# A change to a kernel

A Trainium2 kernel in raw Bass. Each change is traced through the code before it is run; then its result is given, and at the end why.

## The inputs

From the reference program:

~~~python
D_MODEL = 1024
BATCH = 1
SEQ = 256
DEPTH = 1
DEC_BATCH = 1
DEC_SEQ = 64
PAST_LEN = 256
CHUNK = 64
QBLOCK = 128
RMS_EPS = 1e-6
SSM_GROUPS = 32
SSM_GROUP_CH = 16
SSM_WIDTH = SSM_GROUPS * SSM_GROUP_CH
SSM_STATE = 64
DT_MIN = 0.001
DT_MAX = 0.1
MLA_HEADS = 8
QK_NOPE = 64
QK_ROPE = 32
QK_HEAD = QK_NOPE + QK_ROPE
V_HEAD = 64
Q_LORA = 384
KV_LORA = 256
ROPE_BASE = 10000.0
MLA_WIDTH = MLA_HEADS * V_HEAD
MEM_TOKENS = 256
MEM_HEADS = 4
MEM_HEAD = 128
MEM_WIDTH = MEM_HEADS * MEM_HEAD
N_BRANCHES = 3
IN_WIDTH = SSM_WIDTH + Q_LORA + KV_LORA + QK_ROPE + MEM_WIDTH + N_BRANCHES * D_MODEL
N_EXPERT_GROUPS = 4
EXPERTS_PER_GROUP = 8
N_EXPERTS = N_EXPERT_GROUPS * EXPERTS_PER_GROUP
TOP_K_IN_GROUP = 2
EXPERT_FF = 256
kernel_name = "hybrid_s5_mla_memxattn_hiermoe_stream_step"
~~~

The reference program's inputs, by name, type and shape:

~~~text
x_prompt: float32 [1, 256, 1024]
x_sample: float32 [1, 64, 1024]
cache_mla_ckv: float32 [1, 1, 256, 256]
cache_mla_kpe: float32 [1, 1, 256, 32]
cache_ssm_re: float32 [1, 1, 32, 64]
cache_ssm_im: float32 [1, 1, 32, 64]
cache_mem_k: float32 [1, 1, 256, 4, 128]
cache_mem_v: float32 [1, 1, 256, 4, 128]
mem_prompt: float32 [1, 256, 1024]
g_attn: float32 [1, 1024]
w_in: float32 [1, 1024, 4768]
ssm_a_re: float32 [1, 32, 64]
ssm_a_im: float32 [1, 32, 64]
ssm_log_dt: float32 [1, 32]
ssm_b_re: float32 [1, 32, 64, 16]
ssm_b_im: float32 [1, 32, 64, 16]
ssm_c_re: float32 [1, 32, 16, 64]
ssm_c_im: float32 [1, 32, 16, 64]
ssm_d: float32 [1, 512]
w_glu: float32 [1, 512, 2048]
g_qlat: float32 [1, 384]
w_uq: float32 [1, 384, 768]
g_kvlat: float32 [1, 256]
w_ukv: float32 [1, 256, 1024]
g_qn: float32 [1, 96]
g_kn: float32 [1, 96]
w_o_mla: float32 [1, 512, 1024]
g_mem: float32 [1, 1024]
w_mem_kv: float32 [1, 1024, 1024]
g_mqn: float32 [1, 128]
g_mkn: float32 [1, 128]
w_o_mem: float32 [1, 512, 1024]
w_out: float32 [1, 1024, 1024]
g_ffn: float32 [1, 1024]
w_rg: float32 [1, 1024, 4]
b_rg: float32 [1, 4]
w_re: float32 [1, 1024, 32]
b_re: float32 [1, 4, 8]
w_e1: float32 [1, 32, 1024, 256]
w_e3: float32 [1, 32, 1024, 256]
w_e2: float32 [1, 32, 256, 1024]
~~~

## The kernel

This version passes the check below. Parts that the changes do not touch are left out, as marked.

~~~python
import math
from contextlib import ExitStack
import numpy as np
import concourse.bass as bass
from concourse import mybir
F32 = mybir.dt.float32
I32 = mybir.dt.int32
ALU = mybir.AluOpType
ACT = mybir.ActivationFunctionType
AX = mybir.AxisListType
D = 1024
KD = D // 128
SEQ, DEC, PAST, MEMT = 256, 64, 256, 256
TOK = SEQ + DEC
TILES = [(0, 128), (128, 128), (256, 64)]
NT = len(TILES)
# ... lines 17 to 27 left out
NE, FF = NG * EPG, 256
B = 32
PAIRS, TEAM = NE // 2, 128 // B
TEAMS = NE // TEAM
# ... lines 32 to 36 left out
UPS, DOWNS = 7, 6
# ... lines 38 to 44 left out
def layout(parts):
    at, out = 0, {}
# ... lines 47 to 102 left out
KQ_UNITS = [("k", j, half) for j in range(5) for half in (0, 1)] + [("q", t, half) for t in range(NT) for half in (0, 1)]
# ... lines 104 to 131 left out
def middle():
# ... lines 133 to 232 left out
    put("last_y")
# ... lines 234 to 243 left out
LAST_WOUT = [("wout", 2, 0), ("wout", 2, 1), ("wout", 0, 2)]
SUMS = [(2, (0, 1)), (0, (0,)), (0, (1,)), (1, (0,)), (1, (1,))]
ADDS = sum(len(cs) for _, cs in SUMS)
# ... lines 247 to 255 stand in the diff
def emptier(unit):
    if unit[0] in ("mem", "mla"):
        return {"S": "act", "PT": "act", "O": "dve", "OT": "act"}[unit[1]]
    return "dve" if unit[0].startswith("out") else "act"
def units_in_order():
    out = [(("xT", t, g), ("dve", "act")[g]) for t in range(NT) for g in range(2)]
    out += [(("u", 0), "act"), ("par", "act")] + [(("u", m), "act") for m in range(1, 4)]
# ... lines 263 to 270 left out
UNIT_NO = {k: n for n, (k, _) in enumerate(UNITS)}
def last_use():
# ... lines 273 to 276 left out
    for g, (d0, nd) in enumerate(DGROUPS):
# ... lines 278 to 280 left out
    for g, (d0, nd) in enumerate(OGROUPS):
# ... lines 282 to 287 left out
NORM_NO = {k: n for n, k in enumerate(NORMS)}
NORM_WIDTH = {"x": D, "m": D, "ql": QL, "ck": KVL, "qm": MD, "mk": MD, "kq": QK, "f": D}
NORM_HEADS = {"x": 1, "m": 1, "ql": 1, "ck": 1, "qm": MH, "mk": MH, "kq": 4, "f": 1}
def norm_rows(key):
# ... lines 292 to 294 left out
    if kind == "kq":
        what, j, _ = KQ_UNITS[n]
        return KEYS[j][1] if what == "k" else TILES[j][1]
    return TILES[n][1]
class Steps:
    def __init__(self, eng, own):
        self.eng, self.own, self.count = eng, own, {}
    def mark(self, ins, sem=None, by=1):
        sem = self.own if sem is None else sem
        ins.then_inc(sem, by)
        self.count[sem] = self.count.get(sem, 0) + by
# ... lines 306 to 309 left out
def build(nc, a, o, scratch):
    ctx = ExitStack()
    with ctx:
# ... lines 313 to 325 left out
        (X,), _ = place(at0, ("X", [128, NT, D]))
        (cst, halves), at2 = place(at1, ("cst", [128, NCONST]), ("halves", [128, 4]))
        (sums, rstd, means), at3 = place(at2, ("sums", [128, len(NORMS), 4]), ("rstd", [128, len(NORMS), 4]), ("means", [128, len(NORMS), 4]))
        (hid, hidT, WG, tmp, rid_ov), _ = place(at2, ("hid", [128, 2, 128]), ("hidT", [128, 2, 128]), ("WG", [128, TOK]), ("tmp", [128, NT, 128]),
                                          ("rid_ov", [128, 2, NT]))
# ... lines 331 to 336 left out
        (gateB, turnt), turnt_end = place(at4, ("gateB", [128, KD, TOK]), ("turnt", [128, 2, 2, SEQ // 2]))
        (tab1, gx), gx_end = place(at3, ("tab1", [128, 2, TOK]), ("gx", [128, KD]))
        assert turnt_end <= at5 and gx_end <= at4
        (h2,), _ = place(at4, ("h2", [128, NT, D]))
        (qlat, ckv), at6 = place(at5, ("qlat", [128, NT, QL]), ("ckv", [128, 5, KVL + ROPE]))
        (gateA,), _ = place(at5, ("gateA", [128, KD, TOK]))
# ... lines 343 to 345 left out
        (yT,), _ = place(at5 + size([128, 2, D // 2]), ("yT", [128, KD, 128]))
        (yb, xg, S, Sg, xT), at_routes = place(at5, ("yb", [128, 2, D // 2]), ("xg", [128, D]), ("S", [128, NT, 128]), ("Sg", [128, NT, 128]),
# ... lines 348 to 357 left out
        (junk,), junk_end = place(at7, ("junk", [128, D], mybir.dt.bfloat16))
        (rs, ridg, ovf, ovi), routes_end = place(at_routes, ("rs", [128, 24, NT]), ("ridg", [128, 2, NT, TEAMS]), ("ovf", [1, 2, OV_TEAMS * TEAM]),
# ... lines 360 to 362 left out
        (mk, mv, qmem, mem, memT), at9 = place(at8, *memory, ("mem", [128, 2, D]), ("memT", [128, KD, MEMT]))
        at9 = at8 + 38912
        (mkT, qmT), _ = place(at8 + 22528, ("mkT", [128, 2, MH, MEMT]), ("qmT", [128, MH, TOK]))
        (ckT, qlT, V, kT), _ = place(at8, ("ckT", [128, 2, 576]), ("qlT", [128, 3, TOK]), ("V", [128, 5, 512]), ("kT", [128, H, 576]))
# ... lines 367 to 370 left out
        (trig, wB, wC, rotA, rotB, hS, tab0), at12 = place(
            at11, ("trig", [128, 2, GP, BASE]), ("wB", [128, 2, 4, 128]), ("wC", [128, 2, 4, 128]),
            ("rotA", [128, 2, TOK]), ("rotB", [128, 2, TOK]), ("hS", [128, 4, 2, TOK]), ("tab0", [128, 2, TOK]))
        tabs = (tab0, tab1)
        (finrow,), _ = place(at11, ("finrow", [GP, 4, 128]))
        (hT, oTmem, oTmla), at13 = place(at12, ("hT", [128, KD, TOK]), ("oTmem", [128, 4, TOK]), ("oTmla", [128, 4, TOK]))
        (gsmall,), _ = place(at12 + size(hT.shape) + size(oTmem.shape), ("gsmall", [128, QL + KVL + 2 * QK + 2 * MD]))
        late = max(at13, at8 + 4 * 16384 + 5 * 8192)
# ... lines 379 to 384 stand in the diff
        def crossed(t):
            return (crossed0, crossed1)[t // 2][:, t % 2, :]
        (s5raw, dtraw), _ = place(late + 10240, ("s5raw", [GP, 5, 128]), ("dtraw", [GP, 2]))
        E13, E2 = [None] * UPS, [None] * DOWNS
        at = at8
        for kind, n in (("up", 0), ("up", 1), ("down", 0), ("down", 1), ("up", 2), ("up", 3), ("down", 2), ("down", 3), ("down", 4)):
            if kind == "up":
                (E13[n],), at = place(at, (f"E13_{n}", [128, 2, KD, FF]))
            else:
                (E2[n],), at = place(at, (f"E2_{n}", [128, 2, D]))
        (E2[5], E13[4], E13[5], E13[6]), at15 = place(late, ("E2_5", [128, 2, D]), *[(f"E13_{n}", [128, 2, KD, FF]) for n in (4, 5, 6)])
        PS = ctx.enter_context(nc.psum_tensor("PS", [128, 8, 512], F32))
        BU, YB, FIRST_ROWS = 5, 7, 5
        LAST_RANKS = len(UNITS) % RING
        def const(name, rows_=128):
            x, y = CONST[name] if name in CONST else EARLY[name]
            return (cst if name in CONST else early)[0:rows_, x:y]
        ident = const("ident")
# ... lines 403 to 408 left out
        names = """x0_loaded x1_loaded x2_loaded x_again gx_loaded params_loaded ident_loaded const_loaded early_loaded warm_ready gains_loaded mem_loaded s5_loaded cache_loaded
            gffn_loaded router_loaded psum_full emptied_act emptied_dve sums_ready rstd_ready h_ready mem_ready
            s5_raw_ready s5_scaled s5_mag_ready s5_reduced s5_sin_ready s5_den s5_rden s5_padded s5_angles s5_trig turn_tables
            bu_full bu_free h_state y_full y_skipped y_square y_inner y_tanh z_ready finals_copied finals_full
            finals_out ql_ready ck_ready qm_ready mk_ready scores_max kq_ready gcol_ready gcol_loaded merged h2_ready
# ... lines 414 to 420 stand in the diff
        down_loaded = [sem(f"down_loaded{i}") for i in range(DOWNS)]
        def bank(key):
            return PS[:, UNIT_NO[key] % RING, :]
# ... lines 424 to 431 left out
        def chunk_source(name):
# ... lines 433 to 447 left out
            if name.startswith("gate"):
                c = C_GATE + D * {"A": BRANCH_A, "B": BRANCH_B, "C": BRANCH_C}[name[4]] + 128 * d0
# ... lines 450 to 453 left out
            if name.startswith("glu"):
                w = a["w_glu"][0].rearrange("(k p) n -> p k n", p=128)
                n = 128 * nd
                return [(dst[:, :, 0:n], w[:, :, 128 * d0:128 * d0 + n]),
                        (dst[:, :, n:2 * n], w[:, :, D + 128 * d0:D + 128 * d0 + n])]
# ... lines 459 to 469 left out
        def _(sp):
            st = Steps(sp, None)
            stored = []
            def store(dst, src):
                stored.append(st.mark(sp.dma_start(dst, src), s["stored"], 16))
# ... lines 475 to 500 left out
            for n, name in enumerate(("ssm_b_re", "ssm_b_im")):
# ... lines 502 to 504 left out
            for n, name in enumerate(("ssm_c_re", "ssm_c_im")):
# ... lines 506 to 510 left out
            for n, name in enumerate(("g_kn", "g_qn")):
# ... lines 512 to 523 left out
            for t in range(2):
                sp.wait_ge(s["mk_ready"], t + 1)
                sp.wait_ge(*emptied_at(UNIT_NO["mv1", t]))
                store(o["mem_k"][128 * t:128 * t + 128, :], mk[:, 0, t, :])
                store(o["mem_v"][128 * t:128 * t + 128, :], mv[:, 0, t, :])
            for n in range(CHUNK_NO["gateC0"], CHUNK_NO["uq"] + 1):
                load_chunk(n)
            for t, (f, n) in enumerate(TILES):
                sp.wait_ge(s["ck_ready"], t + 1)
                j = KEY_OF_TILE[t]
                store(o["ckv_p"][f:f + n, :] if t < 2 else o["ckv_s"], ckv[0:n, j, 0:KVL])
                store(o["kpe_p"][f:f + n, :] if t < 2 else o["kpe_s"], ckv[0:n, j, KVL:])
# ... lines 536 to 538 left out
            for t, (f, n) in enumerate(TILES):
                sp.dma_start(X[0:n, t, :], xp[f:f + n, :] if t < 2 else xs).then_inc(s["x_again"], 16)
            sp.wait_ge(s["h_state"], GP)
            sp.dma_start(grow[:], a["g_ffn"][0].partition_broadcast(128)).then_inc(s["gffn_loaded"], 16)
            sp.wait_ge(s["finals_out"], 1)
# ... lines 544 to 550 stand in the diff
                for j0, j1 in ((0, 2),) if e < NE - 1 else ((0, 1), (1, 2)):
                    sp.dma_start(E2[e % DOWNS][:, j0:j1, :], e2_src[:, e, j0:j1, :])                        .then_inc(down_loaded[e % DOWNS] if j0 == 0 else s["last_down_loaded"], 16)
            def done(key):
# ... lines 554 to 562 left out
            load_up(0)
            load_down(0)
            load_chunk(CHUNK_NO["glu1"])
            load_up(1)
            load_down(1)
            load_chunk(CHUNK_NO["glu2"])
            st.after(stored[-1])
            load_up(2)
            load_up(3)
            load_chunk(CHUNK_NO["wout0"])
            done(("outB", KD - 1))
            load_down(2)
            load_chunk(CHUNK_NO["wout1"])
            load_chunk(CHUNK_NO["wout2"])
            load_down(3)
            load_down(4)
            sp.wait_ge(s["merged"], KD)
            load_down(5)
            done(LAST_WOUT[NT - 1])
# ... lines 582 to 595 stand in the diff
                sp.wait_ge(s["y_mm"], PAIRS)
                with sp.Fori(0, OV_TEAMS) as i:
                    sp.wait_ge(s["ov_done"], i + 1)
                    for b in range(TEAM):
                        e = sp.value_load(ovi[0:1, bass.ds(TEAM * i + b, 1)], min_val=0, max_val=NE - 1)
                        for n in range(2):
                            sp.dma_start(E13[b][:, n, :, :], e13_src[n][:, bass.ds(e, 1), :, :].rearrange("p e k n -> p (e k) n"))\
# ... lines 603 to 614 stand in the diff
            mm = nc.tensor.matmul
            def begin(key):
                n = UNIT_NO[key]
# ... lines 618 to 628 left out
            def warmed(times):
                for _ in range(times):
                    mm(PS[:, YB, 0:256], wB[:, 0, 0, :], wB[:, 0, 1:3, :], start=True, stop=True)
# ... lines 632 to 634 left out
            for t, (f, n) in enumerate(TILES):
                for g in range(2):
                    pe.wait_ge(s["h_ready"], 2 * t + g + 1)
                    out = begin(("xT", t, g))
                    for k in range(4):
                        ins = nc.tensor.transpose(out[:, k * n:k * n + n], Hn[0:n, t, 4 * g + k::KD], ident[0:n, 0:n])
                    end(ins)
                    warmed(((0, 2), (0, 1), (1, 2))[t][g])
            def feature_major(key, w, cols, rhs, kt):
                out = begin(key)
                for k in range(kt):
                    ins = mm(out[:, 0:TOK], w[:, k, cols:cols + 128], rhs[:, k, :], start=(k == 0), stop=(k == kt - 1))
                end(ins)
            def token_major(key, w, c0, cols, lhs, f, n, kt, blocks=None):
                out = begin(key)
                for k in range(kt):
                    if blocks is not None:
                        pe.wait_ge(blocks, k + 1)
                    for r, part in column_parts(n, cols):
                        ins = mm(out[r:r + n, 0:part.stop - part.start], lhs[:, k, f:f + n], w[:, k, c0 + part.start:c0 + part.stop],
# ... lines 655 to 700 left out
            def s5_turn(q):
# ... lines 702 to 708 left out
                mm(PS[:, BU + 1, 0:TOK], wB[x:x + 32, 1, t, :], crossed(t)[x:x + 32], start=True, stop=True).then_inc(s["bu_full"], 1)
# ... lines 710 to 727 left out
            def attention(kind, units, step, m):
# ... lines 729 to 744 left out
                    if step == "S":
                        for x in range(nh):
                            for c in range(parts):
# ... lines 748 to 750 left out
                                else:
                                    k0 = 0 if t < 2 else 256
# ... lines 753 to 755 left out
                    elif step == "PT":
                        emptied((kind, "S", m))
                        at = 0
# ... lines 759 to 764 left out
                    else:
                        emptied((kind, "PT", m))
                        dv = MD if mem_ else VH
                        for x in range(nh):
                            for b, rows_ in enumerate(kb):
                                for c in range(parts):
                                    h = h0 + nh * c + x
                                    at = 128 * (x * len(kb) + b) + n * c
# ... lines 773 to 796 left out
            def latents_up(m):
                what, j, half = KQ_UNITS[m]
# ... lines 799 to 806 left out
            def heads_transposed(m):
                what, j, half = KQ_UNITS[m]
# ... lines 809 to 867 left out
            def first_ranks():
                pe.wait_ge(s["onehot_ready"], 1)
                pe.wait_ge(s["const_loaded"], 16)
                mm(PS[:, YB, 0:NE], const("upper"), both[:, 0, :], start=True, stop=True).then_inc(s["rank_full"], 1)
            def next_ranks():
                pe.wait_ge(s["onehot_ready"], 2)
                mm(PS[:, YB, NE:2 * NE], const("upper"), both[:, 1, :], start=True, stop=False)
                mm(PS[:, YB, NE:2 * NE], const("ones"), both[:, 0, :], start=False, stop=True).then_inc(s["rank_full"], 1)
                for t in range(NT - 1):
                    mm(PS[:, LAST_RANKS, 0:2 * NE], const("ones"), both[:, t:t + 1, :].broadcast_to([128, 2, NE]), start=(t == 0), stop=False)
            def last_ranks():
                pe.wait_ge(s["onehot_ready"], NT)
                mm(PS[:, LAST_RANKS, 0:NE], const("upper", DEC), both[0:DEC, 2, :], start=False, stop=False)
                mm(PS[:, LAST_RANKS, NE:2 * NE], const("ones", DEC), both[0:DEC, 2, :], start=False, stop=True).then_inc(s["rank_full"], 1)
# ... lines 882 to 930 left out
            def row_transposes(full):
                for k in range(KD):
                    ins = nc.tensor.transpose(PS[:, k // 4, 128 * (k % 4):128 * (k % 4) + 128], xg[:, k::KD], ident)
# ... lines 934 to 938 left out
            def weight_transposes(full):
                for t, (f, n) in enumerate(TILES):
                    ins = nc.tensor.transpose(PS[:, 7, f:f + n], Sg[0:n, t, :], ident[0:n, 0:n])
                ins.then_inc(full, 1)
            def spread(g):
                pe.wait_ge(s["gated"], g + 1)
                if g > 0:
                    pe.wait_ge(s["sum_added"], added_by(len(SUMS) * (g - 1) + 3))
                weight_transposes(s["weights_full"])
            def up(p):
                for e in (2 * p, 2 * p + 1):
                    pe.wait_ge(up_loaded[e % UPS], 32 * (e // UPS + 1))
                pe.wait_ge(s["xt_ready"], 2 * (p // 2) + 1)
                if p >= 2:
                    pe.wait_ge(s["hid_ready"], p - 1)
# ... lines 954 to 961 stand in the diff
                for n, slot in enumerate(slots):
                    for j in range(2):
                        r = 64 * n + B * j
                        ins = mm(PS[r:r + B, 2 + par, 0:FF], xT[:, k, place_ + B * n:place_ + B * n + B],
                                 E13[slot][:, :, k, 128 * j:128 * j + 128], start=(k == 0), stop=(k == KD - 1))
                return ins
            def hid_transpose(p):
                par = p % 2
# ... lines 970 to 972 left out
                nc.tensor.transpose(PS[:, 4, 0:128], hid[:, par, :], ident).then_inc(s["ht_full"], 1)
            def down(p):
                for e in (2 * p, 2 * p + 1):
                    pe.wait_ge(down_loaded[e % DOWNS], 16 * (e // DOWNS + 1))
                pe.wait_ge(s["ht_ready"], p + 1)
# ... lines 978 to 989 stand in the diff
                            ins = mm(PS[r:r + B, 5, :], hidT[:, par, 64 * n + B * j:64 * n + B * j + B],
                                     E2[slot][:, j, 512 * c:512 * c + 512], start=(j == 0), stop=(j == 1))
                return ins
            def sum_products(n):
                t, cs = SUMS[n % len(SUMS)]
                f, rows_ = TILES[t]
                for c in cs:
                    r = 64 * c if len(cs) > 1 else 0
                    ins = mm(PS[r:r + rows_, sum_bank(n), :], WG[:, f:f + rows_], yb[:, c, :], start=True, stop=True)
                return ins
            def add_team(g, ns):
                for n in ns:
                    m = len(SUMS) * g + n
                    if n == 0:
                        pe.wait_ge(s["weights_ready"], g + 1)
                        pe.wait_ge(s["y_dve"], 2 * g + 2)
# ... lines 1006 to 1020 stand in the diff
                    choose(p // 2 + 1)
                hid_transpose(p)
                if p > 0 and p % 2 == 0:
                    add_team(p // 2 - 1, range(3, len(SUMS)))
                elif p % 2 == 1 and p < PAIRS - 1:
# ... lines 1026 to 1035 stand in the diff
                    rows_done(0, s["ov_rows_full"])
                    pe.wait_ge(s["ov_rows_ready"], 2 * i + 2)
                    row_transposes(s["ov_xt_full"])
# ... lines 1039 to 1042 left out
                    for h in range(2):
# ... lines 1044 to 1047 left out
                        nc.tensor.transpose(PS[:, 4, 0:128], hid[:, h, :], ident).then_inc(s["ov_ht_full"], 1)
# ... lines 1049 to 1051 left out
                        down_products([2 * h, 2 * h + 1], h).then_inc(s["ov_y_mm"], 1)
                    pe.wait_ge(s["ov_weights_ready"], i + 1)
                    pe.wait_ge(s["ov_y_dve"], 2 * i + 2)
                    for n in range(len(SUMS)):
                        if n >= 2:
                            pe.wait_ge(s["ov_added"], ADDS * i + added_by(n - 2))
                        sum_products(n).then_inc(s["ov_sum_full"], 1)
        @block.scalar
        def _(act):
            st = Steps(act, s["act_step"])
            fn = nc.scalar.activation
# ... lines 1063 to 1066 left out
            def empty(dst, src, func=ACT.Copy, **kw):
                return st.mark(fn(dst, src, func, **kw), s["emptied_act"])
            def empty_rows(dst, src, n):
                parts = column_parts(n, dst.free_size())
                return [st.mark(fn(dst[:, part], src[r:r + n, 0:part.stop - part.start], ACT.Copy),
                                s["emptied_act"] if part.stop == dst.free_size() else None) for r, part in parts]
            def sumsq(key, srcs, *after):
                n = norm_rows(key)
                st.after(*after)
                for h, src in enumerate(srcs):
# ... lines 1077 to 1097 left out
            def s5_functions():
                act.wait_ge(s["s5_scaled"], 1)
                fn(s5tmp[:, 2, :], s5tmp[:, 0, :], ACT.Exp).then_inc(s["s5_mag_ready"], 1)
                act.wait_ge(s["s5_reduced"], 1)
                fn(s5tmp[:, 5, :], s5tmp[:, 4, :], ACT.Sin).then_inc(s["s5_sin_ready"], 1)
                fn(s5tmp[:, 6, :], s5tmp[:, 4, :], ACT.Sin, scale=0.5).then_inc(s["s5_sin_ready"], 1)
# ... lines 1104 to 1178 left out
            def query_latents(t):
                f, n = TILES[t]
                if t == 0:
                    act.wait_ge(s["stored"], 16 * 10)
# ... lines 1183 to 1186 left out
            def latents_up(m):
                what, j, half = KQ_UNITS[m]
# ... lines 1189 to 1206 left out
            def heads_transposed(m):
                what, j, half = KQ_UNITS[m]
# ... lines 1209 to 1218 left out
            def y_squared(t):
# ... lines 1220 to 1222 left out
                fn(gelu[:, t % 2, :], uT[:, t, :], ACT.Square).then_inc(s["y_square"], 1)
            def y_tanh(t):
                act.wait_ge(s["y_inner"], t + 1)
                fn(gelu[:, t % 2, :], gelu[:, t % 2, :], ACT.Tanh, scale=math.sqrt(2 / math.pi)).then_inc(s["y_tanh"], 1)
            run = {"mkT": memory_keys, "qmT": memory_queries, "qlT": query_latents, "ckT": key_latents, "kq": latents_up,
                   "kqT": heads_transposed, "s5T": s5_operand, "finals": last_states, "z0": y_squared, "z2": y_tanh}
            for kind, *which in MIDDLE:
# ... lines 1230 to 1233 left out
                elif kind.startswith("gate"):
                    if (kind, which[0]) == ("gateA", 0):
                        act.wait_ge(s["stored"], 16 * 10)
                    dst = {"A": gateA, "B": gateB, "C": mergedT}[kind[-1]]
                    empty(dst[:, which[0], :], full((kind, which[0]))[:, 0:TOK], ACT.Tanh, scale=0.5)
                elif kind in CHUNK_NO:
                    projection(kind, *which)
            for d in range(KD):
# ... lines 1242 to 1244 left out
                empty(gsig[:, d % 2, :], src[:, 0:TOK], ACT.Tanh, scale=0.5)
            for t, (f, n) in enumerate(TILES):
                act.wait_ge(*emptied_at(UNIT_NO[LAST_WOUT[t]]))
                sumsq(("f", t), [X[0:n, t, :]])
# ... lines 1249 to 1251 left out
            fn(ex4[:, 1], ex4[:, 0], ACT.Exp).then_inc(s["logits_exp"], 1)
            act.wait_ge(s["logits_in"], 2)
            fn(rs[:, 5, :], rs[:, 4, :], ACT.Exp).then_inc(s["logits_exp"], 1)
            def copies(g, full, dst, ready, *after, banks=0):
                for h in range(2):
# ... lines 1257 to 1259 left out
                    fn(dst[:, 512 * h:512 * h + 512], PS[:, banks + h, :], ACT.Copy).then_inc(ready, 1)
            xT_flat = xT[:].rearrange("p k n -> p (k n)")
            def row_copies(g):
                copies(g, s["rows_full"], xg, s["rows_ready"], *([(s["xt_full"], 2 * g)] if g > 0 else []),
                       banks=0 if g > 0 else FIRST_ROWS)
            def x_copies(g):
                copies(g, s["xt_full"], xT_flat, s["xt_ready"], *([(s["ab_full"], 2 * g)] if g > 0 else []))
            def weight_copy(g):
                act.wait_ge(s["weights_full"], g + 1)
# ... lines 1269 to 1274 stand in the diff
                if p >= 2:
                    act.wait_ge(s["ht_full"], p - 1)
                fn(hid[:, par, :], PS[:, 2 + par, 0:128], ACT.Tanh, scale=0.5).then_inc(s["tanh_ready"], 1)
            def y_copy(p):
# ... lines 1279 to 1285 stand in the diff
                gate(p)
                if p % 2 == 0:
                    weight_copy(p // 2)
                elif p < PAIRS - 1:
                    row_copies(p // 2 + 1)
# ... lines 1291 to 1296 stand in the diff
                    act.wait_ge(s["ov_rows_full"], 2 * i + 2)
                    for h in range(2):
                        fn(xg[:, 512 * h:512 * h + 512], PS[:, h, :], ACT.Copy).then_inc(s["ov_rows_ready"], 1)
                    act.wait_ge(s["ov_xt_full"], 2 * i + 2)
                    for h in range(2):
                        fn(xT_flat[:, 512 * h:512 * h + 512], PS[:, h, :], ACT.Copy).then_inc(s["ov_xt_ready"], 1)
                    act.wait_ge(s["ov_weights_full"], i + 1)
                    fn(WG[:], PS[:, 7, 0:TOK], ACT.Copy).then_inc(s["ov_weights_ready"], 1)
                    for h in range(2):
                        act.wait_ge(s["ov_ab"], 2 * i + h + 1)
                        fn(hid[:, h, :], PS[:, 2 + h, 0:128], ACT.Tanh, scale=0.5).then_inc(s["ov_tanh"], 1)
        @block.vector
        def _(dve):
            st = Steps(dve, s["dve_step"])
# ... lines 1311 to 1321 left out
            def scaled_heads(rows_, key, heads, gain, ready):
                n = norm_rows(key)
                r = norm(key)
                for h in range(heads):
                    ins = V_.scalar_tensor_tensor(rows_[:, h, :], rows_[:, h, :], r[:, h:h + 1], gain[0:n], ALU.mult, ALU.mult)
# ... lines 1327 to 1330 left out
            def x_rows(t, g):
                n = TILES[t][1]
                dst, src = (x[0:n, t, :].rearrange("p (i k) -> p i k", k=KD)[:, :, 4 * g:4 * g + 4] for x in (Hn, X0))
                V_.tensor_scalar(dst, src, norm(("x", t)), None, ALU.mult).then_inc(s["h_ready"], 1)
            def x_copy(t):
                f, n = TILES[t]
                src = full(("xT", t, 0))[:, 0:4 * n].rearrange("p (k n) -> p k n", k=4)
                st.mark(V_.tensor_tensor(hT[:, 0:4, f:f + n], src, gx[:, 0:4, None].broadcast_to([128, 4, n]), ALU.mult), s["emptied_dve"])
            for n, x in enumerate((0.625, -0.375)):
# ... lines 1340 to 1361 left out
            while n < BASE:
# ... lines 1363 to 1365 left out
                c0, s0 = cosT[:, :, 0:n], sinT[:, :, 0:n]
# ... lines 1367 to 1428 left out
            def attention(kind, units, step, m):
# ... lines 1430 to 1437 left out
                if step == "S":
                    src = full((kind, "S", m))[:, 0:nh * nk]
                    heads = src.rearrange("p (h k) -> p h k", h=nh)
                    if kind == "mla" and t < 2:
                        mask = const(f"mask{t}")[0:n, None, :].broadcast_to([n, nh, nk])
                        link(V_.scalar_tensor_tensor(heads, heads, SCALE_MLA, mask, ALU.mult, ALU.add))
                        V_.tensor_reduce(w[:, 0, 0:nh], heads, AX.X, ALU.max, negate=True).then_inc(s["scores_max"], 1)
# ... lines 1445 to 1475 left out
            def heads_up(m):
                what, j, half = KQ_UNITS[m]
# ... lines 1478 to 1670 left out
            st.mark(V_.tensor_tensor(ridg[:], wide(home, TEAMS), const("teams")[:, None, None, :].broadcast_to([128, 2, NT, TEAMS]),
# ... lines 1672 to 1675 left out
            st.mark(V_.tensor_reduce(nb, ncmp[:], AX.X, ALU.add))
            link(V_.tensor_reduce(j2, jcmp[:], AX.X, ALU.add))
# ... lines 1678 to 1686 left out
            link(V_.scalar_tensor_tensor(rid, ex2, float(B), rank2, ALU.mult, ALU.add))
            link(V_.tensor_tensor(ovcmp[:], incl[0:1, None, :].broadcast_to([1, NOV, NE]),
                                  const("iota")[0:1, 0:NOV, None].broadcast_to([1, NOV, NE]), ALU.is_le))
            link(V_.tensor_reduce(ovf[:, 0, 0:NOV], ovcmp[:], AX.X, ALU.add))
# ... lines 1691 to 1695 left out
            link(V_.tensor_reduce(first, filled, AX.X, ALU.add))
            V_.tensor_copy(ovi[:, OV_TEAMS * TEAM:], first).then_inc(s["ov_ready"], 1)
            st.mark(V_.tensor_scalar(rid_ov[:], rid, float(NE * B), None, ALU.subtract))
            dve.sem_inc(s["ov_done"], 1)
            def hidden(p):
                dve.wait_ge(s["tanh_ready"], p + 1)
                hidden_products(p % 2, s["dve_moe"], p, s["hid_ready"])
            def hidden_products(par, half, n, ready):
                h, ab = hid[:, par, :], PS[:, 2 + par, :]
                V_.scalar_tensor_tensor(h, h, 1.0, ab[:, 0:128], ALU.add, ALU.mult).then_inc(half, 1)
                dve.wait_ge(half, n + 1)
                V_.tensor_tensor(h, h, ab[:, 128:256], ALU.mult).then_inc(ready, 1)
            def hid_copy(p):
                par = p % 2
                dve.wait_ge(s["ht_full"], p + 1)
                if p >= 2:
                    dve.wait_ge(s["y_mm"], p - 1)
                V_.tensor_copy(hidT[:, par, :], PS[:, 4, 0:128]).then_inc(s["ht_ready"], 1)
            def y_copy(p):
# ... lines 1715 to 1721 stand in the diff
                dve.wait_ge(s["gated"], g)
                x = ridg[:, :, :, g:g + 1]
                choose(x, range(NT))
                weigh(x)
            def sums_of(n):
                t, cs = SUMS[n % len(SUMS)]
                rows_ = TILES[t][1]
                for c in cs:
                    r = 64 * c if len(cs) > 1 else 0
                    x = X[0:rows_, t, 512 * c:512 * c + 512]
                    yield V_.tensor_tensor(x, x, PS[r:r + rows_, sum_bank(n), :], ALU.add)
            def add_team(g, ns):
                for n in ns:
                    m = len(SUMS) * g + n
                    dve.wait_ge(s["sum_full"], m + 1)
                    for ins in sums_of(m):
                        ins.then_inc(s["sum_added"], 1)
            for p in range(PAIRS):
                if p % 2 == 1 and p < PAIRS - 1:
                    next_team(p // 2 + 1)
                hidden(p)
                if p > 0 and p % 2 == 0:
                    add_team(p // 2 - 1, range(3))
                hid_copy(p)
                if p > 0 and p % 2 == 0:
                    add_team(p // 2 - 1, range(3, len(SUMS)))
# ... lines 1748 to 1756 stand in the diff
                    for t in range(NT):
                        first_places(t, x).then_inc(s["ov_step"], 1)
                    dve.wait_ge(s["ov_step"], OV_STEPS * i + 3)
                    for t in range(NT):
                        all_places(t, x).then_inc(s["ov_chosen"], 1)
                    for k in range(2):
                        for t in range(NT):
                            gated_places(k, t, x).then_inc(s["ov_step"], 1)
                    dve.wait_ge(s["ov_step"], OV_STEPS * i + 9)
                    all_gated().then_inc(s["ov_gated"], 1)
                    V_.tensor_scalar(rid_ov[:], rid_ov[:], 128.0, None, ALU.subtract).then_inc(s["ov_step"], 1)
                    for h in range(2):
                        dve.wait_ge(s["ov_tanh"], 2 * i + h + 1)
                        hidden_products(h, s["ov_half"], 2 * i + h, s["ov_hid"])
                        dve.wait_ge(s["ov_ht_full"], 2 * i + h + 1)
                        V_.tensor_copy(hidT[:, h, :], PS[:, 4, 0:128]).then_inc(s["ov_ht_ready"], 1)
                        dve.wait_ge(s["ov_y_mm"], 2 * i + h + 1)
                        V_.tensor_copy(yb[64 * h:64 * h + 64, 0, :], PS[0:64, 5, :]).then_inc(s["ov_step"], 1)
                        V_.tensor_copy(yb[64 * h:64 * h + 64, 1, :], PS[64:128, 5, :]).then_inc(s["ov_y_dve"], 1)
                    dve.wait_ge(s["ov_step"], OV_STEPS * i + OV_STEPS)
                    dve.wait_ge(s["ov_y_dve"], 2 * i + 2)
                    for n in range(len(SUMS)):
                        dve.wait_ge(s["ov_sum_full"], len(SUMS) * i + n + 1)
                        for ins in sums_of(n):
                            ins.then_inc(s["ov_added"], 1)
                    dve.wait_ge(s["ov_added"], ADDS * i + ADDS)
                    dve.sem_inc(s["ov_done"], 1)
        @block.gpsimd
        def _(pool):
            st = Steps(pool, s["pool_step"])
# ... lines 1787 to 1789 left out
            def norms(first, last):
                for n in range(first, last):
                    key = NORMS[n]
                    rows_, heads = norm_rows(key), NORM_HEADS[key[0]]
                    pool.wait_ge(s["sums_ready"], n + 1)
                    link(g_.tensor_scalar(means[0:rows_, n, 0:heads], sums[0:rows_, n, 0:heads], 1.0 / NORM_WIDTH[key[0]], EPS, ALU.mult, ALU.add))
                    g_.tensor_tensor(rstd[0:rows_, n, 0:heads], means[0:rows_, n, 0:heads], halves[0:rows_, 0:heads], ALU.pow)\
# ... lines 1797 to 1801 left out
            pool.wait_ge(*emptied_at(UNIT_NO["par"]))
# ... lines 1803 to 1809 left out
            c1 = 6.28125
# ... lines 1811 to 1853 left out
            def turn_tables(q):
# ... lines 1855 to 1867 left out
                g_.tensor_copy(T[:, :, SEQ:TOK], T[:, :, 0:DEC]).then_inc(s["turn_tables"], 1)
# ... lines 1869 to 1902 left out
~~~

## The check

Each version is built for the chip and then run in the instruction-level simulator with its race detector on. The run must end, and the outputs must be finite and agree with the reference within bounds. A version can fail by a data race, a semaphore race, a deadlock, NaN or inf, wrong values, a read of memory that it has not written, or a refusal by the build. The simulator fills memory that was never written with NaN and refuses most reads of bytes that still belong to an earlier tile. The race detector takes semaphore waits and drains, with what follows from them, as order. Queue order serves between TensorE's matmuls and transposes, except in the row-tile case below; on another engine it does not order a compute instruction's write after an earlier compute instruction's read, whatever the distance. It also counts as data races, when nothing orders them, two engines on one PSUM bank and 32-partition quadrant, reads included; two matmuls from different row tiles of one tiling mode into one bank and quadrant; and two Pool instructions in which different Q7 cores both read or both write the same 16 partitions, the cores being counted from each operand's start partition. A wait on an engine's compute instruction covers its earlier compute instructions. Most reads of SBUF or PSUM bytes last written under another tensor's name are refused, padding included.

## Change 1, to the kernel above

~~~diff
--- before.py
+++ after.py
@@ -247,9 +247,11 @@
 OV_STEPS = 3 + 6 + 1 + 2
 def added_by(n):
     return ADDS * (n // len(SUMS)) + sum(len(cs) for _, cs in SUMS[:n % len(SUMS) + 1])
-LAST_SUMS = len(SUMS) * (TEAMS - 1)
 def sum_bank(m):
-    return (6, 7, 0, 1, 2)[m - LAST_SUMS] if m >= LAST_SUMS else 6 + m % len(SUMS) % 2
+    return 6 + m % len(SUMS) % 2
+LAST_TILES = (2, 0, 1)
+LAST_BANKS = {(2, 0): (6, 0), (2, 1): (6, 64), (0, 0): (7, 0), (0, 1): (0, 0), (1, 0): (1, 0), (1, 1): (2, 0)}
+LAST_K = 6
 MIDDLE = middle()
 NOT_UNITS = ("turn_in", "turn_scan", "turn_back", "norm_qm", "norm_mk", "norm_kq", "norm_ql", "norm_ck",
              "z0", "z1", "z2", "z3", "last_y", "finals")
@@ -379,6 +381,7 @@
         (uT, gelu, mtmp, mergedT, *W), at14 = place(late, ("uT", [128, 4, TOK]), ("gelu", [128, 2, TOK]), ("mtmp", [128, 2, TOK]),
                                                     ("mergedT", [128, KD, TOK]), *[(f"W{i}", [128, WSLOT]) for i in range(WSLOTS)])
         gsig = gelu
+        last_rows, last_weights = xg[:, 0:512], xg[0:64, 512:512 + TOK]
         (crossed0,), crossed_end = place(at4 + size(bbar.shape) + size(btmp.shape), ("crossed0", [128, 2, TOK]))
         (crossed1,), _ = place(late + size(uT.shape) + size(gelu.shape), ("crossed1", [128, 2, TOK]))
         assert crossed_end <= at4 + 10240
@@ -414,7 +417,7 @@
             router_ready logits_in logits_exp onehot_ready rank_full chosen ov_ready gated rows_full rows_ready weights_full weights_ready xt_full xt_ready
             ab_full tanh_ready hid_ready ht_full ht_ready y_mm y_dve y_act sum_full sum_added
             ov_w ov_chosen ov_gated ov_rows_full ov_rows_ready ov_weights_full ov_weights_ready ov_xt_full ov_xt_ready ov_ab ov_tanh ov_hid ov_ht_full ov_ht_ready ov_y_mm ov_y_dve ov_sum_full
-            ov_added ov_step ov_done stored pe_passed act_step dve_step pool_step dve_moe ov_half last_up_loaded last_down_loaded""".split()
+            ov_added ov_step ov_done stored pe_passed act_step dve_step pool_step dve_moe ov_half last_up_loaded last_down_loaded weights_moved last_y last_full last_act last_dve""".split()
         s = {n: sem(n) for n in names}
         chunk_loaded = [sem(f"chunk_loaded{i}") for i in range(WSLOTS)]
         up_loaded = [sem(f"up_loaded{i}") for i in range(UPS)]
@@ -544,7 +547,7 @@
             for n, name in enumerate(("sre_p", "sim_p", "sre_s", "sim_s")):
                 store(o[name], finrow[:, n, :])
             def load_up(e):
-                for k0, k1 in ((0, KD),) if e < NE - 1 else ((0, KD // 2), (KD // 2, KD)):
+                for k0, k1 in ((0, KD),) if e < NE - 1 else ((0, LAST_K), (LAST_K, KD)):
                     for n in range(2):
                         sp.dma_start(E13[e % UPS][:, n, k0:k1, :], e13_src[n][:, e, k0:k1, :])                            .then_inc(up_loaded[e % UPS] if k0 == 0 else s["last_up_loaded"], 16)
             def load_down(e):
@@ -582,14 +585,18 @@
             for e in range(4, UPS):
                 load_up(e)
             for p in range(PAIRS):
-                if 2 * p + UPS < NE:
+                ups, downs = (range(2 * p + n, min(2 * p + 2 + n, NE)) for n in (UPS, DOWNS))
+                if ups:
                     sp.wait_ge(s["ab_full"], p + 1)
-                    for e in range(2 * p, min(2 * p + 2, NE - UPS)):
-                        load_up(e + UPS)
-                if 2 * p + DOWNS < NE:
+                for e in ups:
+                    if e != NE - 2:
+                        load_up(e)
+                if downs:
                     sp.wait_ge(s["y_mm"], p + 1)
-                    for e in range(2 * p, min(2 * p + 2, NE - DOWNS)):
-                        load_down(e + DOWNS)
+                for e in downs:
+                    load_down(e)
+                if NE - 2 in ups:
+                    load_up(NE - 2)
             sp.wait_ge(s["ov_ready"], 2)
             teams = sp.value_load(ovi[0:1, OV_TEAMS * TEAM:], min_val=0, max_val=OV_TEAMS)
             with sp.If(teams > 0):
@@ -603,12 +610,12 @@
                                 .then_inc(s["ov_w"], 16)
                         sp.dma_start(E2[b][:], e2_src[:, bass.ds(e, 1), :, :].rearrange("p e k n -> p (e k) n")).then_inc(s["ov_w"], 16)
                 sp.wait_ge(s["ov_done"], OV_TEAMS + 1)
-            for n, (t, cs) in enumerate(SUMS):
+            for i, t in enumerate(LAST_TILES):
                 f, rows_ = TILES[t]
-                sp.wait_ge(s["sum_added"], added_by(len(SUMS) * (TEAMS - 1) + n))
                 dst = o["y_p"][f:f + rows_, :] if t < 2 else o["y_s"]
-                c0, c1 = 512 * cs[0], 512 * cs[-1] + 512
-                store(dst[:, c0:c1], X[0:rows_, t, c0:c1])
+                for c, by in enumerate(("last_act", "last_dve")):
+                    sp.wait_ge(s[by], i + 1)
+                    store(dst[:, 512 * c:512 * c + 512], X[0:rows_, t, 512 * c:512 * c + 512])
             st.after(stored[-1])
         @block.tensor
         def _(pe):
@@ -954,8 +961,8 @@
                 for k in range(KD):
                     if k == 4:
                         pe.wait_ge(s["xt_ready"], 2 * (p // 2) + 2)
-                        if p == PAIRS - 1:
-                            pe.wait_ge(s["last_up_loaded"], 32)
+                    if (p, k) == (PAIRS - 1, LAST_K):
+                        pe.wait_ge(s["last_up_loaded"], 32)
                     ins = up_products(k, [(2 * p + n) % UPS for n in range(2)], 64 * (p % 2), p % 2)
                 ins.then_inc(s["ab_full"], 1)
             def up_products(k, slots, place_, par):
@@ -978,12 +985,21 @@
                 if p > 0:
                     pe.wait_ge(s["y_dve"], p)
                     pe.wait_ge(s["y_act"], p)
-                second = (s["last_down_loaded"], 16) if p == PAIRS - 1 else None
-                down_products([(2 * p + n) % DOWNS for n in range(2)], p % 2, second).then_inc(s["y_mm"], 1)
-            def down_products(slots, par, second=None):
+                slots = [(2 * p + n) % DOWNS for n in range(2)]
+                (last_down if p == PAIRS - 1 else down_products)(slots, p % 2).then_inc(s["y_mm"], 1)
+            def last_down(slots, par):
                 for j in range(2):
-                    if j == 1 and second is not None:
-                        pe.wait_ge(*second)
+                    if j == 1:
+                        pe.wait_ge(s["last_down_loaded"], 16)
+                    for half, bank_ in enumerate((5, 4)):
+                        for c in range(2):
+                            for n, slot in enumerate(slots):
+                                r, at = 64 * c + B * n, 512 * c + 256 * half
+                                ins = mm(PS[r:r + B, bank_, 0:256], hidT[:, par, 64 * n + B * j:64 * n + B * j + B],
+                                         E2[slot][:, j, at:at + 256], start=(j == 0), stop=(j == 1))
+                return ins
+            def down_products(slots, par):
+                for j in range(2):
                     for c in range(2):
                         for n, slot in enumerate(slots):
                             r = 64 * c + B * n
@@ -1006,15 +1022,42 @@
                         pe.wait_ge(s["y_act"], 2 * g + 2)
                         if g > 0:
                             pe.wait_ge(s["sum_added"], ADDS * g)
-                    if n >= 2 and m < LAST_SUMS:
+                    if n >= 2:
                         pe.wait_ge(s["sum_added"], added_by(m - 2))
                     sum_products(m).then_inc(s["sum_full"], 1)
+            def last_place(t, c):
+                bank_, r = LAST_BANKS[t, c]
+                return PS[r:r + TILES[t][1], bank_, :]
+            def rows_so_far():
+                pe.wait_ge(s["sum_added"], ADDS * (TEAMS - 1))
+                pe.wait_ge(s["weights_ready"], TEAMS)
+                pe.wait_ge(s["weights_moved"], 1)
+                for t in LAST_TILES:
+                    n = TILES[t][1]
+                    mm(last_place(t, 0), ident[0:n, 0:n], X[0:n, t, 0:512], start=True, stop=False)
+            def add_last_but_one(t, c):
+                f, n = TILES[t]
+                mm(last_place(t, c), WG[0:64, f:f + n], yb[0:64, c, :], start=(c == 1), stop=False)
+            def add_last():
+                pe.wait_ge(s["last_y"], 2)
+                for t in LAST_TILES:
+                    f, n = TILES[t]
+                    for c, weights in enumerate((last_weights[:, f:f + n], WG[64:128, f:f + n])):
+                        mm(last_place(t, c), weights, last_rows[64 * c:64 * c + 64, :], start=False, stop=True).then_inc(s["last_full"], 1)
             x_transposes(0)
             for p in range(PAIRS):
                 if p == PAIRS - 1:
                     pe.wait_ge(s["ov_ready"], 2)
                     teams = pe.value_load(ovi[0:1, OV_TEAMS * TEAM:], min_val=0, max_val=OV_TEAMS)
+                    rows_so_far()
+                    pe.wait_ge(s["y_dve"], PAIRS - 1)
+                    pe.wait_ge(s["y_act"], PAIRS - 1)
+                    for t in LAST_TILES[0:2]:
+                        for c in range(2):
+                            add_last_but_one(t, c)
                 up(p)
+                if p == PAIRS - 1:
+                    add_last_but_one(LAST_TILES[2], 0)
                 if p > 0 and p % 2 == 0:
                     add_team(p // 2 - 1, range(3))
                 elif p % 2 == 1 and p < PAIRS - 1:
@@ -1026,10 +1069,13 @@
                     x_transposes(p // 2 + 1)
                 if p % 2 == 0:
                     spread(p // 2)
+                if p == PAIRS - 1:
+                    add_last_but_one(LAST_TILES[2], 1)
                 down(p)
-            add_team(TEAMS - 1, range(len(SUMS)))
+            add_last()
             with pe.If(teams > 0):
-                pe.wait_ge(s["sum_added"], ADDS * TEAMS)
+                pe.wait_ge(s["last_act"], NT)
+                pe.wait_ge(s["last_dve"], NT)
                 with pe.Fori(0, OV_TEAMS) as i:
                     pe.wait_ge(s["ov_chosen"], NT * i + NT)
                     pe.sem_inc(s["pe_passed"], 1)
@@ -1269,6 +1315,8 @@
                 if g > 0:
                     act.wait_ge(s["sum_full"], len(SUMS) * g)
                 fn(WG[:], PS[:, 7, 0:TOK], ACT.Copy).then_inc(s["weights_ready"], 1)
+                if g == TEAMS - 1:
+                    fn(last_weights, PS[64:128, 7, 0:TOK], ACT.Copy).then_inc(s["weights_moved"], 1)
             def gate(p):
                 par = p % 2
                 act.wait_ge(s["ab_full"], p + 1)
@@ -1279,7 +1327,10 @@
                 act.wait_ge(s["y_mm"], p + 1)
                 if p >= 2 and p % 2 == 0:
                     act.wait_ge(s["sum_full"], len(SUMS) * (p // 2))
-                fn(yb[64 * (p % 2):64 * (p % 2) + 64, 1, :], PS[64:128, 5, :], ACT.Copy).then_inc(s["y_act"], 1)
+                if p == PAIRS - 1:
+                    fn(last_rows[:, 256:512], PS[:, 4, 0:256], ACT.Copy).then_inc(s["last_y"], 1)
+                else:
+                    fn(yb[64 * (p % 2):64 * (p % 2) + 64, 1, :], PS[64:128, 5, :], ACT.Copy).then_inc(s["y_act"], 1)
             row_copies(0)
             x_copies(0)
             for p in range(PAIRS):
@@ -1291,6 +1342,11 @@
                     x_copies(p // 2 + 1)
                 y_copy(p)
             act.wait_ge(s["ov_ready"], 2)
+            for i, t in enumerate(LAST_TILES):
+                bank_, r = LAST_BANKS[t, 0]
+                n = TILES[t][1]
+                act.wait_ge(s["last_full"], 2 * i + 2)
+                fn(X[0:n, t, 0:512], PS[r:r + n, bank_, :], ACT.Copy).then_inc(s["last_act"], 1)
             teams = act.value_load(ovi[0:1, OV_TEAMS * TEAM:], min_val=0, max_val=OV_TEAMS)
             with act.If(teams > 0):
                 with act.Fori(0, OV_TEAMS) as i:
@@ -1715,7 +1771,10 @@
                 dve.wait_ge(s["y_mm"], p + 1)
                 if p >= 2 and p % 2 == 0:
                     dve.wait_ge(s["sum_full"], len(SUMS) * (p // 2))
-                V_.tensor_copy(yb[64 * (p % 2):64 * (p % 2) + 64, 0, :], PS[0:64, 5, :]).then_inc(s["y_dve"], 1)
+                if p == PAIRS - 1:
+                    V_.tensor_copy(last_rows[:, 0:256], PS[:, 5, 0:256]).then_inc(s["last_y"], 1)
+                else:
+                    V_.tensor_copy(yb[64 * (p % 2):64 * (p % 2) + 64, 0, :], PS[0:64, 5, :]).then_inc(s["y_dve"], 1)
             def next_team(g):
                 dve.wait_ge(s["rows_full"], 2 * g)
                 dve.wait_ge(s["weights_full"], g)
@@ -1748,9 +1807,14 @@
                 y_copy(p)
             dve.wait_ge(s["ov_ready"], 2)
             teams = dve.value_load(ovi[0:1, OV_TEAMS * TEAM:], min_val=0, max_val=OV_TEAMS)
-            add_team(TEAMS - 1, range(len(SUMS)))
+            for i, t in enumerate(LAST_TILES):
+                bank_, r = LAST_BANKS[t, 1]
+                n = TILES[t][1]
+                dve.wait_ge(s["last_full"], 2 * i + 2)
+                V_.tensor_tensor(X[0:n, t, 512:D], X[0:n, t, 512:D], PS[r:r + n, bank_, :], ALU.add).then_inc(s["last_dve"], 1)
             with dve.If(teams > 0):
-                dve.wait_ge(s["sum_added"], ADDS * TEAMS)
+                dve.wait_ge(s["last_act"], NT)
+                dve.wait_ge(s["last_dve"], NT)
                 with dve.Fori(0, OV_TEAMS) as i:
                     dve.wait_ge(s["ov_done"], i + 1)
                     x = rid_ov[:, :, :, None]
~~~

### Trace

1. The hunks in order.
- Constants: `sum_bank` loses its last-team branch; `LAST_TILES`, `LAST_BANKS` (banks 6, 7, 0, 1, 2) and `LAST_K = 6` are added.
- SBUF: `last_rows` is xg[:, 0:512] and `last_weights` is xg[0:64, 512:832].
- Semaphores: `weights_moved`, `last_y`, `last_full`, `last_act`, `last_dve`.
- SP: expert 31's up load is cut at k = 6; expert 30's up load moves after the downs; six final stores wait on `last_act`/`last_dve`.
- PE: `last_up_loaded` is awaited at k = 6; `last_down` splits columns over banks 5 and 4; `rows_so_far`, `add_last_but_one` and `add_last` replace `add_team(7)`.
- ACT: a second weight copy, a new last y copy, and copies into X.
- DVE: a new last y copy, and final adds into X.

2. SP loads. PAIRS is 16, NE 32, UPS 7, DOWNS 6.
- p=0: ups 7, 8 and downs 6, 7.
- p=11: ups 29, 30 and downs 28, 29. It loads 29, waits `y_mm` 12, loads the downs, then `load_up(30)`.
- p=12: up 31, downs 30, 31. p=13: both ranges are empty.
- Slot 30%7=2 was last read by expert 23 in pair 11, and `ab_full` 12 was awaited before it. Slot 3 (expert 24, pair 12) is covered by `ab_full` 13.
- The counts hold: `up_loaded[2]` gets 2, 9, 16, 23, 30, five pairs, 160 = 32*(30//7+1); slot 3 gets 160 likewise.
- Can SP stall PE? up(12) needs 24 and 25, issued at p=8 and p=9, so the waits are fed.

3. The split at k=6. The first piece raises `up_loaded[3]` by 32 and the second raises `last_up_loaded` by 32, awaited before k=6 reads E13[3]. k=4 and 5 lie in the first piece. Correct.

4. Does anything still wait for the removed increments? `sum_full` now ends at 35, `sum_added` at 6*7=42, `y_dve` and `y_act` at 15. Printed waits: `sum_full` 5*7=35 (weight_copy(7), y_copy(14)); `sum_added` 42 in `rows_so_far`; `y_dve` 15 in down(15); add_team(6) asks 14. All are met, since add_team(6) runs wholly at p=14. Left-out lines are not guessed at.

5. xg's new life.
- row_copies(7) and x_copies(7) run on ACT at p=13. x_copies waits `xt_full`, raised by PE after the transposes that read xg. ACT's write of `last_weights` at p=14 therefore follows those reads by semaphore.
- DVE and ACT write `last_rows` after `y_mm` 16, a later PE instruction than those transposes.
- All three slices carry xg's name. Columns 0:256, 256:512 and 512:832 are disjoint.
- `last_weights` copies PS[64:128, 7, 0:320], the weights of pair 15, down to partitions 0-63.

6. `last_down`. Row r=64c+32n and column at=512c+256·half: bank 5 receives the first 256 columns of half c, bank 4 the next 256. All 128 rows are written (r = 0, 32, 64, 96), each in its own quadrant, so each `start=(j == 0)` clears only its own zero region.
- Bank 4 was read by hid_copy(15); down waits `ht_ready` 16.
- Bank 5 was read by pair 14's copies; `y_dve` and `y_act` 15 are awaited.
- DVE reads bank 5 and ACT bank 4, so they do not collide.
- `last_rows[64c:64c+64]` then holds half c's 512 columns for pair 15's 64 places, what `add_last` multiplies.

7. Banks of the final sums, against earlier readers.
- Bank 6: team 6's sums, `sum_added` 42.
- Bank 7: both weight copies, `weights_ready` 8 and `weights_moved` 1.
- Banks 0 and 1: x_copies(7); up(14) waits `xt_ready` 16.
- Bank 2 takes (1,1) just before down(15). Its readers are gate(14) and hidden(14). down(14) waited `ht_ready` 15, raised by DVE after hidden(14), which waited on `tanh_ready` 15. Pair 15 uses bank 3. Closed.

8. Accumulation.
- (t,0): identity×X with start=True, then pair 14 with start=False, then pair 15.
- (t,1): pair 14 with start=(c==1)=True, then pair 15.
- Bank 6 holds (2,0) in quadrants 0-1 and (2,1) in 2-3. The Trainium skill's PSUM page says a first matmul clears the bank only over the quadrants written, so neither group loses its bits.
- ACT overwrites X's first half, since X is already in the sum; DVE adds X to the second half. Nothing is counted twice.

9. Different row tiles in one bank and quadrant? `add_last_but_one(t, 1)` uses partitions 0-63, while `add_last` with c=1 uses WG[64:128], into the same place. These are two row tiles of one mode, so queue order does not serve. But `add_last` begins with `pe.wait_ge(s["last_y"], 2)`; both increments follow `y_mm` 16, raised by a matmul behind every `add_last_but_one`. The order comes through semaphores. For c=0 both products use rows 0-63. The K=128 identity products before them for tiles 0 and 1 are in another tiling mode; tile 2's is K=64 at row 0, the same row tile.

10. Operands. Each lhsT/rhs pair shares its start partition (0 or 64). Outputs start at 0 or 64 and are 512 fp32 wide, one bank. DVE's add has one PSUM input.

11. Final reads. ACT and DVE wait `last_full` 2i+2. At i=0 they read bank 6 in different quadrants while PE goes on to 7 and 0; at i=1 they read 7 and 0 while PE is in 1 and 2. ACT's write of X[.., 0:512] follows the identity product's read, an earlier PE instruction. DVE's earlier X adds reach it through `sum_added` 42, PE, `last_full`.

12. Overflow branch. PE and DVE wait `last_act` 3 and `last_dve` 3, so the sum banks have been read and X is whole. SP loads after `y_mm` 16, and its stores follow `ov_done` and the two new counts. `sum_bank(n)` for n<5 is unchanged.

13. Weighing. No certain fault was found. The riskiest access is `add_last`'s row-tile-64 product onto the partial sum of row tile 0; `pe.wait_ge(s["last_y"], 2)` closes it. The next is bank 2, closed by down(14)'s `ht_ready` wait. What is left is a wait in an unseen line and the rounding of X through the PE. The forecast is a pass.

Verdict before the run: it passes the check (chance of passing: 87 in 100).

### Result

The version passed the check. It also gave the right result on a Trainium2 chip.

## Why change 1 passed

A near version failed with a data race:

~~~text
PsumBankConflict: PSUM bank conflict (core 0): PE WRITE(PS) and the earlier Activation READ(PS) both use PSUM bank 7, partitions 64-95, and nothing orders them: the earlier instruction is Activation instruction #407 and engine PE is only synchronized with Activation instructions through #406.
Prior Instruction I-4373 : ACT Activation out=[dt.float32@xg_84_set+512:[[1024, 64], [1, 320]]] in=[dt.float32@PS_set+265728:[[4096, 64], [1, 320]], 0, 1, 0] func=ActivationFunctionType.Copy  update:S[weights_moved]++1
[cut]
~~~

From that version to this one (the hunks that bear on the fault; 2 others are left out):

~~~diff
--- before.py
+++ after.py
@@ -1023,4 +1032,5 @@
                 pe.wait_ge(s["sum_added"], ADDS * (TEAMS - 1))
                 pe.wait_ge(s["weights_ready"], TEAMS)
+                pe.wait_ge(s["weights_moved"], 1)
                 for t in LAST_TILES:
                     n = TILES[t][1]
@@ -1030,5 +1040,4 @@
                 mm(last_place(t, c), WG[0:64, f:f + n], yb[0:64, c, :], start=(c == 1), stop=False)
             def add_last():
-                pe.wait_ge(s["weights_moved"], 1)
                 pe.wait_ge(s["last_y"], 2)
                 for t in LAST_TILES:
~~~

Team 7's sums are built in banks that other engines have just read, and bank 7 has two ACT readers. `weight_copy(7)` first copies `PS[:, 7, 0:TOK]` into `WG` and raises `weights_ready`. It then copies `PS[64:128, 7, 0:TOK]` into `last_weights` and raises `weights_moved`. `rows_so_far` next writes tile 0 into bank 7, all 128 partitions, because `LAST_BANKS[0, 0]` is `(7, 0)`.

The line that keeps this right is `pe.wait_ge(s["weights_moved"], 1)` ahead of those products. In the near version that wait stood only in `add_last`, after the write; of the two copies, `rows_so_far` waited for `weights_ready` alone. The message shows exactly this. The ACT read #407, `update:S[weights_moved]++1`, starts at `PS_set+265728`, which is partition 64, bank 7, while PE was ordered with ACT only through #406, consistent with the `weights_ready` copy.

The rule is in the message and in the Trainium skill's PSUM page: two engines on one bank and 32-partition quadrant need an order. A wait on the first copy gives none for the second. On the chip such a pair can raise `PSUM_COLLISION`; the near version on a chip is not run.

The trace in hindsight. The forecast was right. Step 7 decided it: for bank 7 it listed both weight copies with `weights_ready` 8 and `weights_moved` 1, which is the order the near version lacked. Recounted: `sum_full` ends at 5*7 = 35, `sum_added` at 6*7 = 42, `y_dve` and `y_act` at 15, and the two up slots at 5*32 = 160. Step 10 holds for the final sums alone: `last_down` also writes at partitions 32 and 96, and 256 columns wide, as step 6 has it. Step 13 ranked the row-tile product in `add_last` above bank 7, though the near run broke at bank 7. The pass settles its two doubts for the simulator, an unseen wait and the rounding of X through the PE; the right result on the chip agrees for that run.

To carry over. Where a change adds a second read of a PSUM bank on one engine and gives that bank a new PE writer, check that the writer is ordered after the last read before its first write, for instance by a wait on the semaphore of that read or of a later compute instruction of that engine.
